# A change to a kernel

A Trainium2 kernel in raw Bass. Each change is traced through the code before it is run; then its result is given, and at the end why.

## The inputs

From the reference program:

~~~python
D_MODEL = 1024
BATCH = 1
SEQ = 512
DEPTH = 1
CHUNK = 64
HEAD_DIM = 64
N_HEADS_SB = 8
N_HEADS_CA = 8
D_SB = N_HEADS_SB * HEAD_DIM
D_CA = N_HEADS_CA * HEAD_DIM
D_MIX = D_SB + D_CA
QUERY_BLOCK = 128
LEFT_CHUNKS = 8
BAND = (LEFT_CHUNKS + 1) * CHUNK
REL_CLIP = 128
N_GROUPS = 4
EXPERTS_PER_GROUP = 8
TOP_K = 2
D_EXPERT = 256
LN_EPS = 1e-5
DEEPNORM_ALPHA = (2.0 * DEPTH) ** 0.25
DEEPNORM_BETA = (8.0 * DEPTH) ** -0.25
kernel_name = "hybrid_stickbreak_chunkrel_hmoe_deepnorm"
_drawn_inputs = setup_inputs
def setup_inputs(seed: int = 0) -> dict:
    key = jax.random.key(seed)
    ks = jax.random.split(key, 16)
    f32 = jnp.float32
    d = D_MODEL
    x = jax.random.normal(ks[0], (BATCH, SEQ, d), f32)
    w_in = jax.random.normal(ks[1], (DEPTH, d, 3 * D_SB + 3 * D_CA), f32) * d ** -0.5
    col_scale = jnp.concatenate([
        jnp.ones((2 * D_SB,), f32), jnp.full((D_SB,), DEEPNORM_BETA, f32),
        jnp.ones((2 * D_CA,), f32), jnp.full((D_CA,), DEEPNORM_BETA, f32)])
    w_in = w_in * col_scale
    w_out = jax.random.normal(ks[2], (DEPTH, D_MIX, d), f32) * D_MIX ** -0.5 * DEEPNORM_BETA
    rel_bias = jax.random.normal(ks[3], (DEPTH, N_HEADS_CA, 2 * REL_CLIP + 1), f32) * 0.1
    ln1_g = 1.0 + 0.01 * jax.random.normal(ks[4], (DEPTH, d), f32)
    ln1_b = 0.01 * jax.random.normal(ks[5], (DEPTH, d), f32)
    w_group = jax.random.normal(ks[6], (DEPTH, d, N_GROUPS), f32) * d ** -0.5
    b_group = 0.01 * jax.random.normal(ks[7], (DEPTH, N_GROUPS), f32)
    w_expert = jax.random.normal(ks[8], (DEPTH, N_GROUPS, d, EXPERTS_PER_GROUP), f32) * d ** -0.5
    b_expert = 0.01 * jax.random.normal(ks[9], (DEPTH, N_GROUPS, EXPERTS_PER_GROUP), f32)
    eshape = (DEPTH, N_GROUPS, EXPERTS_PER_GROUP)
    w_gate = jax.random.normal(ks[10], eshape + (d, D_EXPERT), f32) * d ** -0.5
    w_up = jax.random.normal(ks[11], eshape + (d, D_EXPERT), f32) * d ** -0.5 * DEEPNORM_BETA
    w_down = jax.random.normal(ks[12], eshape + (D_EXPERT, d), f32) * D_EXPERT ** -0.5 * DEEPNORM_BETA
    ln2_g = 1.0 + 0.01 * jax.random.normal(ks[13], (DEPTH, d), f32)
    ln2_b = 0.01 * jax.random.normal(ks[14], (DEPTH, d), f32)
    return {"x": x, "w_in": w_in, "w_out": w_out, "rel_bias": rel_bias,
            "ln1_g": ln1_g, "ln1_b": ln1_b, "w_group": w_group, "b_group": b_group,
            "w_expert": w_expert, "b_expert": b_expert, "w_gate": w_gate, "w_up": w_up,
            "w_down": w_down, "ln2_g": ln2_g, "ln2_b": ln2_b}
def setup_inputs(seed=0):
    import zlib
    import numpy as np
    out = dict(_drawn_inputs(seed))
    spreads = {}
    factors = {'rel_bias': 8.0,
     'ln1_g': 4.53,
     'ln1_b': 4.153,
     'b_group': 8.0,
     'b_expert': 8.0,
     'ln2_g': 5.481,
     'ln2_b': 5.744}
    for name, (base, spread) in spreads.items():
        noise = np.random.default_rng([zlib.crc32(name.encode()), seed]).standard_normal(out[name].shape)
        drawn = base * np.exp(spread * noise) if base else spread * noise
        out[name] = __import__('jax').numpy.asarray(drawn.astype(out[name].dtype))
    for name, factor in factors.items():
        out[name] = (out[name] * factor).astype(out[name].dtype)
    return out
~~~

## The kernel

This version passes the check below. Parts that the changes do not touch are left out, as marked.

~~~python
from contextlib import ExitStack
import concourse.bass as bass
from concourse import mybir
F32 = mybir.dt.float32
F32R = mybir.dt.float32r
BF16 = mybir.dt.bfloat16
I32 = mybir.dt.int32
ALU = mybir.AluOpType
ACT = mybir.ActivationFunctionType
AX = mybir.AxisListType
P = 128
NEG = -1e30
# ... lines 13 to 15 left out
ds = bass.ds
def build(nc, x, w_in, w_out, rel_bias, ln1_g, ln1_b, w_group, b_group, w_expert, b_expert,
          w_gate, w_up, w_down, ln2_g, ln2_b, out):
    DEPTH, D, _ = w_in.shape
    S = x.shape[1]
    T = S // P
    KD = D // P
    DH = 64
    D_SB = D // 2
    PAIRS_SB = D_SB // P
    PAIRS = D // P
# ... lines 27 to 29 left out
    G = w_group.shape[2]
    EG = w_expert.shape[3]
    E = G * EG
    F = w_gate.shape[4]
    FB = F // P
    ALPHA = (2.0 * DEPTH) ** 0.25
    SCALE = DH ** -0.5
    SLOTS = 64
    RING = 6
    EXPERT_ROUNDS = E // RING
    assert DEPTH == 1 and T == 4 and KD == 8 and E == 32 and FB == 2 and PAIRS_SB == 4
    CHUNKS_V = KD
    FIRST_QK = CHUNKS_V
    FIRST_OUT = FIRST_QK + 2 * PAIRS
    CHUNKS = FIRST_OUT + KD
    UNITS = T
    W = [(b + 1) * P for b in range(T)]
# ... lines 47 to 50 left out
    with ExitStack() as ctx:
        base = (nc.sbuf_base + 63) // 64 * 64
        top = [base]
        def at(name, shape, dt, offset):
            return nc.alloc_sbuf_tensor_at(name, shape, dt, offset=offset)
# ... lines 56 to 60 left out
        def sb(name, shape, dt=F32):
            t = at(name, shape, dt, top[0])
            top[0] += size(shape, dt)
            return t
# ... lines 65 to 72 stand in the diff
        eps = sb("eps", [P, 1])
        row_sum = sb("row_sum", [P, 2 * T])
        nmean = sb("nmean", [P, 2 * T])
# ... lines 76 to 78 left out
        y_rows_off = top[0]
        y_rows = sb("y_rows", [P, 2, D])
        squares = at("squares", [P, 2, D], F32, y_rows_off)
        xeT = sb("xeT", [P, 2, KD, SLOTS])
        silu_g = sb("silu_g", [P, 2, FB, SLOTS])
        hid = sb("hid", [P, 2, FB, SLOTS])
        idx_all = sb("idx_all", [SLOTS, 2, E], I32)
# ... lines 86 to 91 left out
        before = sb("before", [P, P], BF16)
# ... lines 93 to 128 left out
        arena = (top[0] + 63) // 64 * 64
        top[0] = arena
# ... lines 131 to 134 left out
        Z = sb("Z", [P, 2, 2, S])
# ... lines 136 to 142 left out
        raw = sb("raw", [P, 2, D])
        w_hi = sb("w_hi", [P, 2, D], F32R)
        w_lo = sb("w_lo", [P, 2, D], F32R)
        mask_off = top[0]
        yT_hi = sb("yT_hi", [P, KD, S], F32R)
        yT_lo = sb("yT_lo", [P, KD, S], F32R)
        arena_end = top[0]
        causal_off = top[0]
        causal = sb("causal", [P, S])
        at_rank = at("at_rank", [P, 2 * T, SLOTS], F32, causal_off)
        line = at("line", [HEADS_CA, LINE], F32, mask_off)
# ... lines 154 to 168 stand in the diff
        bank = ctx.enter_context(nc.psum_tensor("bank", [P, 8, 512], F32))
        SC = bank[:, 0:2, :]
        TR = [bank[:, 2, :], bank[:, 3, :]]
        PQ, PK = bank[:, 4, :], bank[:, 5, :]
        PV = bank[:, 6, 0:P]
# ... lines 174 to 180 stand in the diff
        s_mask = sem("s_mask")
        s_rb = sem("s_rb"); s_line = sem("s_line"); s_line_out = sem("s_line_out"); s_bias = sem("s_bias")
        s_bmask = sem("s_bmask")
# ... lines 184 to 187 left out
        s_pq = sem("s_pq"); s_pk = sem("s_pk"); s_q = sem("s_q"); s_k = sem("s_k")
# ... lines 189 to 197 left out
        s_pv = [sem("s_pv0"), sem("s_pv1")]
        s_y = sem("s_y"); s_yt = sem("s_yt"); s_yTh = sem("s_yTh"); s_yTl = sem("s_yTl")
        s_mix = sem("s_mix")
        s_vec = sem("s_vec"); s_vec2 = sem("s_vec2")
        s_res = sem("s_res"); s_mean = sem("s_mean"); s_centred = sem("s_centred"); s_sq = sem("s_sq")
        s_sqrt = sem("s_sqrt"); s_rstd = sem("s_rstd"); s_gain = sem("s_gain"); s_h = sem("s_h")
# ... lines 204 to 207 left out
        s_slots = sem("s_slots"); s_empty = sem("s_empty"); s_lower = sem("s_lower"); s_slotted = sem("s_slotted"); s_idx = sem("s_idx")
        s_xe0 = sem("s_xe0")
        s_w = [sem(f"s_w{r}") for r in range(RING)]
# ... lines 211 to 217 stand in the diff
        s_scaled = sem("s_scaled")
        s_res1 = sem("s_res1"); s_out = sem("s_out")
# ... lines 220 to 224 left out
        w_gate_v = w_gate.rearrange("l g e (p c) f -> p (l g e) (c f)", p=P)
        w_up_v = w_up.rearrange("l g e (p c) f -> p (l g e) (c f)", p=P)
        w_down_v = w_down.rearrange("l g e (b p) d -> p (l g e) b d", p=P)
        y_v = y_dram.rearrange("(k t p) d -> p k t d", k=2, p=P)
        def everywhere(row, n):
# ... lines 230 to 235 stand in the diff
        block = ctx.enter_context(nc.Block())
        @block.sync
        def _(sp):
            for t in range(T):
                sp.dma_start(hx[:, t, :], x_v[:, t, :]).then_inc(s_x[t], 16)
            def chunk_free(n):
                if not isinstance(n, int) or n >= 2:
                    sp.wait_ge(s_hi, n - 1)
                    sp.wait_ge(s_lo, n - 1)
            for n in range(CHUNKS_V):
                chunk_free(n)
                src = bass.AP(w_in_v.tensor, w_in_v[:, n, 2 * D_SB:2 * D_SB + 1].offset,
                              [[3 * D, P], [3 * D_SB, 2], [1, D_SB]])
# ... lines 249 to 258 left out
            for first_col, first_pair, pairs in ((0, 0, PAIRS_SB), (3 * D_SB, PAIRS_SB, PAIRS - PAIRS_SB)):
                with sp.Fori(0, pairs) as i:
                    for j in range(2):
                        chunk_free(FIRST_QK + 2 * first_pair + j + 2 * i)
                        sp.nop(nofuse=True)
                        src = w_in_v[:, :, ds(first_col + j * D_SB + P * i, P)]
                        sp.dma_start(raw[:, j, :].rearrange("p (c m) -> p c m", c=KD), src).then_inc(s_raw[j], 16)
                if first_pair == 0:
                    sp.dma_start(gain[:, :], everywhere(ln1_g[0], D)).then_inc(s_vec, 16)
                    sp.dma_start(shift[:, :], everywhere(ln1_b[0], D)).then_inc(s_vec, 16)
                    sp.dma_start(b_route[:, 0:G], everywhere(b_group[0], G)).then_inc(s_rw, 16)
                    sp.dma_start(b_route[:, G:], everywhere(b_expert[0], E)).then_inc(s_rw, 16)
                    with nc.allow_non_contiguous_dma(reason="router weights, once, short rows"):
                        sp.dma_start(w_route[:, :, 0:G], w_group[0].rearrange("(p c) g -> p c g", p=P)
                                     ).then_inc(s_rw, 16)
# ... lines 274 to 295 stand in the diff
                sp.wait_ge(s_h, t + 1)
# ... lines 297 to 304 stand in the diff
                    sp.nop(nofuse=True)
                    expert_weights(r, rd * RING + r)
# ... lines 307 to 312 stand in the diff
                with sp.Fori(1, n_passes) as ps:
                    with sp.Fori(0, E) as e:
                        sp.wait_ge(s_dn, E * ps + e)
                        sp.nop(nofuse=True)
                        expert_weights(0, e)
# ... lines 318 to 323 left out
            for t in range(T):
                sp.wait_ge(s_h, T + t + 1)
                sp.dma_start(out_v[:, t, :], hx[:, t, :]).then_inc(s_out, 16)
            sp.wait_ge(s_out, 16 * T)
        @block.gpsimd
        def _(pool):
# ... lines 330 to 338 left out
            pool.iota(iota_i[:, :], pattern=[[1, SLOTS]], base=0, channel_multiplier=0).then_inc(s_const, 1)
# ... lines 340 to 345 left out
            def low_part(n, slot):
                pool.wait_ge(s_hi, n + 1)
                nc.gpsimd.tensor_tensor(w_lo[:, slot, :], raw[:, slot, :], w_hi[:, slot, :].bitcast(F32),
                                        ALU.subtract).then_inc(s_lo, 1)
# ... lines 350 to 359 left out
            with pool.Fori(0, PAIRS_SB) as i:
# ... lines 361 to 363 left out
                low_part(FIRST_QK + 4 + 2 * i, 0)
                relu(i, 3)
# ... lines 366 to 375 stand in the diff
            pool.wait_ge(s_logit, T)
            pool.memset(xe[:, :, :], 0.0).then_inc(s_xe0, 1)
# ... lines 378 to 380 left out
            def get(q, n, e):
                nc.gpsimd.tensor_copy(idx_get[:, q:q + 1], idx_all[:, 0, ds(e, 1)]).then_inc(s_gidx, 1)
# ... lines 383 to 386 left out
                    in_offset=bass.IndirectOffsetOnAxis(ap=idx_get[:, q:q + 1], axis=0), bounds_check=S - 1,
                    oob_is_err=False).then_inc(s_get[q], 16)
# ... lines 389 to 395 stand in the diff
                    out=y_dram, out_offset=bass.IndirectOffsetOnAxis(ap=idx_put[:, q:q + 1], axis=0),
                    in_=y_rows[0:SLOTS, q, :], in_offset=None, bounds_check=2 * S - 1,
                    oob_is_err=False).then_inc(s_put[q], 16)
            get(0, 0, 0)
            get(1, 1, 1)
            def step(q, n, use, last=False):
                if not last:
                    pool.wait_ge(s_xeT, n + 1)
                    pool.nop(nofuse=True)
                    get(q, n + 2, n + 2)
                if not isinstance(n, int) or n >= 2:
                    pool.wait_ge(s_put[q], 16 * use)
                    pool.nop(nofuse=True)
                put(q, n, n)
# ... lines 410 to 416 left out
            for q in range(2):
                pool.wait_ge(s_put[q], 16 * (E // 2))
            pool.wait_ge(s_passes, 1)
            n_passes = pool.value_load(passes_i[0:1, 0:1], min_val=0, max_val=S // SLOTS)
            with pool.If(n_passes > 1):
                with pool.Fori(1, n_passes) as ps:
                    pool.wait_ge(s_idx, ps + 1)
                    pool.nop(nofuse=True)
                    with pool.Fori(0, E) as e:
                        n = E * ps + e
                        get(0, n, e)
                        put(0, n, e)
                        pool.wait_ge(s_put[0], 16 * n + (16 - 8 * E))
                        pool.nop(nofuse=True)
            with pool.Else():
                pool.nop(nofuse=True)
# ... lines 433 to 439 stand in the diff
            act.sem_inc(s_wlog, CREDIT_WLOG)
            act.sem_inc(s_scan, CREDIT_SCAN)
            for h in range(2):
                act.sem_inc(s_tr[h], CREDIT_TR)
                act.sem_inc(s_wT[h], CREDIT_WT)
                act.sem_inc(s_pv[h], CREDIT_PV)
            act.sem_inc(s_y, CREDIT_Y)
# ... lines 447 to 449 left out
            def high_part(n, slot, use, used=None):
                act.wait_ge(s_raw[slot], 16 * use + 16)
# ... lines 452 to 454 left out
                nc.scalar.activation(w_hi[:, slot, :], raw[:, slot, :], ACT.Copy).then_inc(s_hi, 1)
            def turned_x(c):
                act.wait_ge(s_xT, c + 1)
                nc.scalar.activation(xT_hi[:, c, :], bank[:, c, :], ACT.Copy).then_inc(s_xTh, 1)
# ... lines 459 to 469 left out
            for b in (4, 0, 2, 6):
                nc.scalar.activation(values[:, b % 4, (b // 4) * D_SB:(b // 4 + 1) * D_SB], bank[:, b, :],
                                     ACT.Copy).then_inc(s_vout_a, 1)
                if b == 4:
                    high_part(FIRST_QK + 1, 1, FIRST_QK // 2, (s_vused, CHUNKS_V))
            def k_high(i):
                act.wait_ge(s_pk, i + 1)
# ... lines 477 to 486 left out
            def weights_out(i, o, h=0):
                b, u = ORDER[o], unit(i, o)
                act.wait_ge(s_tr[h], u + 1 + CREDIT_TR)
                act.wait_ge(s_pv[h], u + CREDIT_PV)
                nc.scalar.activation(wT[:, h, 0:W[b]], TR[h][:, 0:W[b]], ACT.Copy).then_inc(s_wT[h], 1)
# ... lines 492 to 522 left out
            def soft_weights(i, o):
                b, u = ORDER[o], unit(i, o)
                act.wait_ge(s_nmx, u - UNITS * PAIRS_SB + 1)
# ... lines 526 to 569 left out
            for t in range(T):
                act.wait_ge(s_hT, t + 1)
                nc.scalar.activation(hT[:, 0:KD // 2, t * P:(t + 1) * P],
                                     bank[:, 2 * t, :].rearrange("p (c s) -> p c s", c=KD // 2), ACT.Copy
# ... lines 574 to 576 left out
            act.wait_ge(s_eexp, 1)
            nc.scalar.activation(eexp[:, :], edif[:, :], ACT.Exp).then_inc(s_eexp, 1)
            act.wait_ge(s_hst, 16 * T)
# ... lines 580 to 604 stand in the diff
        @block.vector
        def _(dve):
            dve.wait_ge(s_rb, 16)
# ... lines 608 to 611 left out
            for c in range(KD):
                dve.wait_ge(s_xTh, c + 1)
                nc.vector.tensor_tensor(xT_lo[:, c, :], bank[:, c, :], xT_hi[:, c, :].bitcast(F32),
                                        ALU.subtract).then_inc(s_xTl, 1)
# ... lines 616 to 620 left out
            nc.vector.tensor_scalar(iota_big[:, :], iota_f[:, 0:EG], BIG, None, ALU.add).then_inc(s_bmask, 1)
# ... lines 622 to 650 left out
            def weights_out(i, o, h=1):
                b, u = ORDER[o], unit(i, o)
                dve.wait_ge(s_tr[h], u + 1 + CREDIT_TR)
                dve.wait_ge(s_pv[h], u + CREDIT_PV)
# ... lines 655 to 657 left out
            def masked(i, o):
# ... lines 659 to 661 left out
                nc.vector.tensor_tensor(Z[:, b % 2, :, 0:W[b]], SC[:, :, 0:W[b]],
                                        causal[:, S - W[b]:].unsqueeze(1).broadcast_to([P, 2, W[b]]),
                                        ALU.add).then_inc(s_z, 1)
            def later_sum(i, o):
# ... lines 666 to 674 left out
                nc.vector.tensor_tensor(z, z, L[:, b % 2, :, 0:W[b]], ALU.subtract).then_inc(s_wlog, 1)
            def y_free(i):
                dve.wait_ge(s_yt, i + 1)
            def y_out(i, o):
                b, u = ORDER[o], unit(i, o)
                dve.wait_ge(s_pv[1], u + 1 + CREDIT_PV)
                if o == 0:
                    y_free(i)
                nc.vector.tensor_copy(y_pair[:, b, :], PV).then_inc(s_y, 1)
            def pair_out(i):
                dve.wait_ge(s_yt, i + 2)
                nc.vector.tensor_scalar(yT_hi[:, ds(i, 1), :].rearrange("p c s -> p (c s)"), YT, 1.0, None,
                                        ALU.mult).then_inc(s_yTh, 1)
                dve.wait_ge(s_yTh, i + 1)
                nc.vector.tensor_tensor(yT_lo[:, ds(i, 1), :].rearrange("p c s -> p (c s)"), YT,
                                        yT_hi[:, ds(i, 1), :].rearrange("p c s -> p (c s)").bitcast(F32),
                                        ALU.subtract).then_inc(s_yTl, 1)
# ... lines 692 to 714 left out
            def biased(i, o):
# ... lines 716 to 719 left out
                nc.vector.tensor_tensor(Z[:, b % 2, :, 0:W[b]], SC[:, :, 0:W[b]], heads, ALU.add).then_inc(s_z, 1)
# ... lines 721 to 729 left out
            def soft_y_out(i, o):
                b, u = ORDER[o], unit(i, o)
                dve.wait_ge(s_pv[1], u + 1 + CREDIT_PV)
# ... lines 733 to 735 left out
                nc.vector.tensor_tensor(y_pair[:, b, :].rearrange("p (h d) -> p h d", h=2),
                                        PV.rearrange("p (h d) -> p h d", h=2),
                                        pinv[:, o, :].unsqueeze(2).broadcast_to([P, 2, DH]),
                                        ALU.mult).then_inc(s_y, 1)
# ... lines 740 to 762 left out
            with dve.Fori(PAIRS_SB, PAIRS - 1) as i:
                softmax_pair(i, True)
            softmax_pair(PAIRS - 1, False)
            def mean(n):
                dve.wait_ge(s_res, n + 1)
                nc.vector.tensor_scalar(nmean[:, n:n + 1], row_sum[:, n:n + 1], -1.0 / D, None, ALU.mult
                                        ).then_inc(s_mean, 1)
            def scaled(n):
                t = n % T
                dve.wait_ge(s_sqrt, n + 1)
                nc.vector.reciprocal(rstd[:, n:n + 1], std[:, n:n + 1]).then_inc(s_rstd, 1)
                dve.wait_ge(s_rstd, n + 1)
                nc.vector.scalar_tensor_tensor(out=hx[:, t, :], in0=hx[:, t, :], scalar=rstd[:, n:n + 1],
                                               in1=gain[:, :], op0=ALU.mult, op1=ALU.mult).then_inc(s_gain, 1)
            dve.wait_ge(s_vec, 32)
            for t in range(T):
                dve.wait_ge(s_mix, t + 1)
                nc.vector.scalar_tensor_tensor(out=hx[:, t, :], in0=hx[:, t, :], scalar=ALPHA,
                                               in1=bank[:, 2 * t:2 * t + 2, :].rearrange("p b n -> p (b n)"),
                                               op0=ALU.mult, op1=ALU.add, accum_out=row_sum[:, t:t + 1]
                                               ).then_inc(s_res, 1)
                mean(t)
                if t >= 2:
                    scaled(t - 2)
            scaled(T - 2)
            scaled(T - 1)
# ... lines 789 to 830 left out
            nc.vector.tensor_tensor(edif[:, :], emax[:, 1, :], emax[:, 0, :], ALU.subtract).then_inc(s_eexp, 1)
# ... lines 832 to 850 left out
            def fill_slots(ps):
# ... lines 852 to 855 left out
                dve.wait_ge(s_slotted, ps + 1)
# ... lines 857 to 859 left out
                dve.wait_ge(s_empty, ps + 1)
                nc.vector.scalar_tensor_tensor(out=idx_all[:, :, :], in0=found, scalar=-1.0, in1=empty[:, :, :],
                                               op0=ALU.add, op1=ALU.add).then_inc(s_idx, 1)
# ... lines 863 to 871 left out
            then(nc.vector.tensor_scalar(esum[:, :], eexp[:, :], 1.0, None, ALU.add))
            then(nc.vector.reciprocal(einv[:, :], esum[:, :]))
            then(nc.vector.tensor_tensor(gate[:, 0, :], einv[:, :], gprob[:, :], ALU.mult))
            then(nc.vector.tensor_tensor(gate[:, 1, :], eexp[:, :], gate[:, 0, :], ALU.mult))
            def step(q, n):
                dve.wait_ge(s_xeT, n + 1)
                wait_gu(n)
                nc.vector.tensor_copy(xeT[:, q, :, :], XE).then_inc(s_xeTs, 1)
            def wait_gu(n):
                if not isinstance(n, int) or n >= 2:
# ... lines 882 to 909 stand in the diff
                    dve.wait_ge(s_put[0], 16 * E * ps + (-8 * E))
                    nc.vector.tensor_scalar(rank[:, :, :], rank[:, :, :], float(-SLOTS), None, ALU.add
                                            ).then_inc(s_lower, 1)
                    dve.wait_ge(s_lower, ps)
                    fill_slots(ps)
# ... lines 915 to 922 stand in the diff
            dve.wait_ge(s_vec2, 32)
            for t in range(T):
                dve.wait_ge(s_first[t], 32)
                n = T + t
                nc.vector.scalar_tensor_tensor(out=hx[:, t, :], in0=first_y[:, t, :], scalar=gate[:, 0, t:t + 1],
                                               in1=hx[:, t, :], op0=ALU.mult, op1=ALU.add).then_inc(s_res1, 1)
                dve.wait_ge(s_res1, t + 1)
                nc.vector.scalar_tensor_tensor(out=hx[:, t, :], in0=second_y[:, t, :], scalar=gate[:, 1, t:t + 1],
                                               in1=hx[:, t, :], op0=ALU.mult, op1=ALU.add,
                                               accum_out=row_sum[:, n:n + 1]).then_inc(s_res, 1)
                mean(n)
                if t >= 1:
                    scaled(n - 1)
            scaled(2 * T - 1)
        @block.tensor
        def _(pe):
            pe.wait_ge(s_ident, 2)
            for c in range(KD):
                for t in range(T):
                    if c == 0:
                        pe.wait_ge(s_x[t], 16)
                    mm = nc.tensor.transpose(bank[:, c, t * P:(t + 1) * P], hx[:, t, c * P:(c + 1) * P], ident[:, :])
                mm.then_inc(s_xT, 1)
# ... lines 946 to 949 left out
            for c in range(KD):
                pe.wait_ge(s_lo, c + 1)
                for g in range(2):
                    for t in range(T):
# ... lines 954 to 957 left out
                        mm = split_products(bank[:, 4 * g + t, :], xT_hi[:, c, a], xT_lo[:, c, a],
                                            w_hi[:, c % 2, n], w_lo[:, c % 2, n], c == 0, c == KD - 1)
                mm.then_inc(s_vused, 1)
            def project(dst, n, slot, cs, done):
                if cs.start == 0:
                    pe.wait_ge(s_lo, n + 1)
                for c in range(KD)[cs]:
                    w = slice(c * P, (c + 1) * P)
                    mm = split_products(dst, w_hi[:, slot, w], w_lo[:, slot, w], xT_hi[:, c, :], xT_lo[:, c, :],
                                        c == 0, c == KD - 1)
                if cs.stop == KD:
                    mm.then_inc(done, 1)
# ... lines 970 to 977 left out
            def scores(i, o):
# ... lines 979 to 983 left out
                for h in range(2):
                    q = q_both[:, h, b * P:(b + 1) * P]
                    nc.tensor.matmul(SC[:, h, 0:W[b]], q, k_hi[:, h, 0:W[b]], start=True, stop=False)
                    mm = nc.tensor.matmul(SC[:, h, 0:W[b]], q, k_lo[:, h, 0:W[b]], start=False, stop=True)
                mm.then_inc(s_sc, 1)
            def turn(i, o):
                b, u = ORDER[o], unit(i, o)
                pe.wait_ge(s_p, u + 1)
                for h in range(2):
                    pe.wait_ge(s_wT[h], u + CREDIT_WT)
                    for j in range(b + 1):
                        mm = nc.tensor.transpose(TR[h][:, j * P:(j + 1) * P], Z[:, b % 2, h, j * P:(j + 1) * P],
                                                 ident[:, :])
                    mm.then_inc(s_tr[h], 1)
            def combine(i, o):
                b, u = ORDER[o], unit(i, o)
                pe.wait_ge(s_y, u + CREDIT_Y)
                for h in range(2):
                    pe.wait_ge(s_wT[h], u + 1 + CREDIT_WT)
                    for j in range(b + 1):
                        v = values[:, j, ds(i * P + h * DH, DH)] if not isinstance(i, int) else \
                            values[:, j, i * P + h * DH:i * P + (h + 1) * DH]
                        mm = nc.tensor.matmul(PV[:, h * DH:(h + 1) * DH], wT[:, h, j * P:(j + 1) * P], v,
                                              start=(j == 0), stop=(j == b))
                    mm.then_inc(s_pv[h], 1)
            def turn_y(i):
                pe.wait_ge(s_y, unit(i + 1, 0) + CREDIT_Y)
                pe.wait_ge(s_yTl, i + 1)
                for t in range(T):
                    mm = nc.tensor.transpose(YT[:, t * P:(t + 1) * P], y_pair[:, t, :], ident[:, :])
                mm.then_inc(s_yt, 1)
# ... lines 1015 to 1047 left out
            for c in range(KD):
                pe.wait_ge(s_lo, FIRST_OUT + c + 1)
                if c == 0:
                    pe.wait_ge(s_yTl, PAIRS + 1)
                for t in range(T):
                    for j in range(2):
                        a = slice(t * P, (t + 1) * P)
                        n = slice(j * 512, (j + 1) * 512)
                        mm = split_products(bank[:, 2 * t + j, :], yT_hi[:, c, a], yT_lo[:, c, a],
                                            w_hi[:, c % 2, n], w_lo[:, c % 2, n], c == 0, c == KD - 1)
                    if c == KD - 1:
                        mm.then_inc(s_mix, 1)
                if c < KD - 1:
                    mm.then_inc(s_oused, 1)
            for t in range(T):
                pe.wait_ge(s_h, t + 1)
                for c in range(KD):
                    mm = nc.tensor.transpose(bank[:, 2 * t + c // 4, c % 4 * P:(c % 4 + 1) * P], hx[:, t, c::KD],
                                             ident[:, :])
                mm.then_inc(s_hT, 1)
            pe.wait_ge(s_rw, 16 * (3 + G))
            for t in range(T):
                pe.wait_ge(s_hTe_act, t + 1)
                pe.wait_ge(s_hTe_dve, t + 1)
                for c in range(KD):
                    mm = nc.tensor.matmul(bank[:, 0, t * (G + E):(t + 1) * (G + E)], hT[:, c, t * P:(t + 1) * P],
                                          w_route[:, c, :], start=(c == 0), stop=(c == KD - 1))
                mm.then_inc(s_logit, 1)
# ... lines 1076 to 1081 left out
            for t in range(T):
                mm = nc.tensor.matmul(bank[:, 2, 0:E], ones[:, :], chosen_b[:, t, :], start=(t == 0),
                                      stop=(t == T - 1))
            mm.then_inc(s_rank, 1)
            def slots(ps):
                pe.wait_ge(s_slots, ps + 1)
                for j in range(2 * T):
                    mm = nc.tensor.matmul(bank[0:SLOTS, 7, 0:2 * E], at_rank[:, j, :],
                                          ids_at[:, j, :, :].rearrange("p c e -> p (c e)"),
                                          start=(j == 0), stop=(j == 2 * T - 1))
                mm.then_inc(s_slotted, 1)
            slots(0)
            def turn_x(q, n, use):
                pe.wait_ge(s_get[q], 16 * use + 16)
                if not isinstance(n, int) or n > 0:
                    pe.wait_ge(s_xeTs, n)
                    pe.nop(nofuse=True)
                for c in range(KD):
                    mm = nc.tensor.transpose(XE[:, c, :], xe[:, q, c::KD], ident[0:SLOTS, 0:SLOTS])
                mm.then_inc(s_xeT, 1)
            def gate_up(q, n, r, use):
# ... lines 1103 to 1109 stand in the diff
                            mm = nc.tensor.matmul(GU[q][:, first + b, :], w[:, c, b * P:(b + 1) * P],
                                                  xeT[:, q, c, :], start=(c == 0), stop=(c == KD - 1))
# ... lines 1112 to 1142 stand in the diff
                    with pe.Fori(0, E) as e:
                        n = E * ps + e
                        turn_x(0, n, n - E + E // 2)
                        gate_up(0, n, 0, n - E + slot0_uses)
# ... lines 1147 to 1149 left out
_INS = ["x", "w_in", "w_out", "rel_bias", "ln1_g", "ln1_b", "w_group", "b_group", "w_expert", "b_expert",
        "w_gate", "w_up", "w_down", "ln2_g", "ln2_b"]
def kernel(**inputs):
# ... lines 1153 to 1157 left out
    for name in _INS:
        a = np.ascontiguousarray(inputs[name])
        arrays[f"in_{name}"] = a
        args.append(nc.dram_tensor(f"in_{name}", a.shape, F32, kind="ExternalInput").ap())
# ... lines 1162 to 1164 left out
~~~

## The check

Each version is built for the chip and then run in the instruction-level simulator with its race detector on. The run must end, and the outputs must be finite and agree with the reference within bounds. A version can fail by a data race, a semaphore race, a deadlock, NaN or inf, wrong values, a read of memory that it has not written, or a refusal by the build. The simulator fills memory that was never written with NaN and refuses most reads of bytes that still belong to an earlier tile.

## Change 1, to the kernel above

~~~diff
--- before.py
+++ after.py
@@ -65,8 +65,10 @@
         def sem(name):
             return ctx.enter_context(nc.semaphore(name))
         hx = sb("hx", [P, T, D])
+        gain_off = top[0]
         gain = sb("gain", [P, D])
         shift = sb("shift", [P, D])
+        down_hi = at("down_hi", [P, FB, D], F32R, gain_off)
         w_route = sb("w_route", [P, KD, G + E])
         b_route = sb("b_route", [P, G + E])
         ident = sb("ident", [P, P])
@@ -154,15 +156,21 @@
         rb = at("rb", [HEADS_CA, REL], F32, mask_off + 4096)
         assert top[0] <= nc.sbuf_usable_end, (top[0], nc.sbuf_usable_end)
         SLOT = (2 * KD * F + FB * D) * 4
-        gate_w, up_w, down_w = [], [], []
+        gate_w, up_w, down_w, down_lo = [], [], [], []
         for r in range(RING):
             o = arena + r * SLOT
             gate_w.append(at(f"gate_w{r}", [P, KD, F], F32, o))
             up_w.append(at(f"up_w{r}", [P, KD, F], F32, o + KD * F * 4))
             down_w.append(at(f"down_w{r}", [P, FB, D], F32, o + 2 * KD * F * 4))
+            down_lo.append(at(f"down_lo{r}", [P, FB, D], F32R, o + 2 * KD * F * 4))
+        last_slot = arena + (RING - 1) * SLOT
+        gain2 = at("gain2", [P, D], F32, last_slot)
+        shift2 = at("shift2", [P, D], F32, last_slot + D * 4)
         xe_off = arena + RING * SLOT
         xe = at("xe", [SLOTS, 2, D], F32, xe_off)
-        assert xe_off + 2 * D * 4 <= arena_end
+        hid_both_off = xe_off + 2 * D * 4
+        hid_both = at("hid_both", [P, 2, FB, 2 * SLOTS], F32R, hid_both_off)
+        assert hid_both_off + 4 * FB * SLOTS * 4 <= arena_end
         hT = at("hT", [P, KD, S], F32, arena_end - KD * S * 4)
         first_y = at("first_y", [P, T, D], F32, arena)
         second_y = at("second_y", [P, T, D], F32, arena + T * D * 4)
@@ -174,7 +182,7 @@
         YT = bank[:, 7, :]
         XE = bank[:, 6, :].rearrange("p (c s) -> p c s", c=KD)
         GU = [bank[:, 4 + i, 0:2 * FB * SLOTS].rearrange("p (j s) -> p j s", s=SLOTS) for i in range(2)]
-        DN = [bank[0:SLOTS, 2 * i:2 * i + 2, :] for i in range(2)]
+        DN = [bank[:, 2 * i:2 * i + 2, :] for i in range(2)]
         s_x = [sem(f"s_x{t}") for t in range(T)]
         s_ident = sem("s_ident")
         s_const = sem("s_const")
@@ -211,7 +219,8 @@
         s_gidx = sem("s_gidx"); s_pidx = sem("s_pidx")
         s_get = [sem("s_get0"), sem("s_get1")]
         s_xeT = sem("s_xeT"); s_xeTs = sem("s_xeTs")
-        s_gu = sem("s_gu"); s_silu = sem("s_silu"); s_hid = sem("s_hid")
+        s_gu = sem("s_gu"); s_silu = sem("s_silu"); s_prod = sem("s_prod")
+        s_hid_hi = sem("s_hid_hi"); s_hid = sem("s_hid"); s_dhi = sem("s_dhi"); s_dlo = sem("s_dlo")
         s_dn = sem("s_dn"); s_ya = sem("s_ya"); s_yd = sem("s_yd")
         s_put = [sem("s_put0"), sem("s_put1")]; s_all = sem("s_all")
         s_first = [sem(f"s_first{t}") for t in range(T)]
@@ -230,6 +239,7 @@
             return bass.AP(row.tensor, row.offset, [[0, P], [1, n]])
         def unit(i, o):
             return UNITS * i + o
+        slot0_uses = (E + RING - 1) // RING
         ORDER = list(range(T - 1, -1, -1))
         CREDIT_TR, CREDIT_WT, CREDIT_PV, CREDIT_Y = 2, 1, 1, 1
         CREDIT_WLOG, CREDIT_SCAN, CREDIT_Z = 2, 1, 1
@@ -274,22 +284,32 @@
                         for g in range(G):
                             sp.dma_start(w_route[:, :, G + g * EG:G + (g + 1) * EG],
                                          w_expert[0, g].rearrange("(p c) e -> p c e", p=P)).then_inc(s_rw, 16)
+            def expert_matrix(r, e, which):
+                one = slice(e, e + 1) if isinstance(e, int) else ds(e, 1)
+                if which == 0:
+                    sp.dma_start(gate_w[r][:, :, :].rearrange("p c f -> p (c f)"),
+                                 w_gate_v[:, one, :].rearrange("p e n -> p (e n)")).then_inc(s_w[r], 16)
+                elif which == 1:
+                    sp.dma_start(up_w[r][:, :, :].rearrange("p c f -> p (c f)"),
+                                 w_up_v[:, one, :].rearrange("p e n -> p (e n)")).then_inc(s_w[r], 16)
+                else:
+                    sp.dma_start(down_w[r][:, :, :],
+                                 w_down_v[:, one, :, :].rearrange("p e b d -> p (e b) d")).then_inc(s_w[r], 16)
+            def expert_weights(r, e):
+                for which in range(3):
+                    expert_matrix(r, e, which)
             for n in range(FIRST_OUT, CHUNKS):
                 chunk_free(n)
                 sp.dma_start(raw[:, n % 2, :], w_out_v[:, n - FIRST_OUT, :]).then_inc(s_raw[n % 2], 16)
-            def expert_weights(r, e):
-                one = slice(e, e + 1) if isinstance(e, int) else ds(e, 1)
-                sp.dma_start(gate_w[r][:, :, :].rearrange("p c f -> p (c f)"),
-                             w_gate_v[:, one, :].rearrange("p e n -> p (e n)")).then_inc(s_w[r], 16)
-                sp.dma_start(up_w[r][:, :, :].rearrange("p c f -> p (c f)"),
-                             w_up_v[:, one, :].rearrange("p e n -> p (e n)")).then_inc(s_w[r], 16)
-                sp.dma_start(down_w[r][:, :, :],
-                             w_down_v[:, one, :, :].rearrange("p e b d -> p (e b) d")).then_inc(s_w[r], 16)
-            sp.wait_ge(s_pk, PAIRS)
-            sp.wait_ge(s_pv[1], PAIRS * UNITS + CREDIT_PV)
-            sp.wait_ge(s_y, PAIRS * UNITS + CREDIT_Y)
-            for r in range(4):
-                expert_weights(r, r)
+                done = n - FIRST_OUT - 1
+                if done == 0:
+                    sp.wait_ge(s_pk, PAIRS)
+                    sp.wait_ge(s_pv[1], PAIRS * UNITS + CREDIT_PV)
+                    sp.wait_ge(s_y, PAIRS * UNITS + CREDIT_Y)
+                if done >= 0:
+                    expert_matrix(done // 3, done // 3, done % 3)
+            for m in range(KD - 1, 3 * 4):
+                expert_matrix(m // 3, m // 3, m % 3)
             sp.wait_ge(s_mix, T)
             expert_weights(4, 4)
             for t in range(T):
@@ -297,8 +317,6 @@
                 sp.dma_start(h_v[:, t, :], hx[:, t, :]).then_inc(s_hst, 16)
             sp.wait_ge(s_logit, T)
             expert_weights(5, 5)
-            sp.dma_start(gain[:, :], everywhere(ln2_g[0], D)).then_inc(s_vec2, 16)
-            sp.dma_start(shift[:, :], everywhere(ln2_b[0], D)).then_inc(s_vec2, 16)
             with sp.Fori(1, EXPERT_ROUNDS) as rd:
                 for r in range(RING):
                     sp.wait_ge(s_dn, rd * RING + (r - RING + 1))
@@ -307,6 +325,9 @@
             for e in range(RING * EXPERT_ROUNDS, E):
                 sp.wait_ge(s_dn, e - RING + 1)
                 expert_weights(e % RING, e)
+            sp.wait_ge(s_dn, (E // RING - 1) * RING + RING)
+            sp.dma_start(gain2[:, :], everywhere(ln2_g[0], D)).then_inc(s_vec2, 16)
+            sp.dma_start(shift2[:, :], everywhere(ln2_b[0], D)).then_inc(s_vec2, 16)
             sp.wait_ge(s_passes, 1)
             n_passes = sp.value_load(passes_i[0:1, 0:1], min_val=0, max_val=S // SLOTS)
             with sp.If(n_passes > 1):
@@ -366,10 +387,10 @@
                 low_part(FIRST_QK + 5 + 2 * i, 1)
             for n in range(FIRST_QK + 4 + 2 * PAIRS_SB, CHUNKS):
                 low_part(n, n % 2)
-            def shifted(n):
+            def shifted(n, vector=shift):
                 t = n % T
                 pool.wait_ge(s_gain, n + 1)
-                nc.gpsimd.tensor_tensor(hx[:, t, :], hx[:, t, :], shift[:, :], ALU.add).then_inc(s_h, 1)
+                nc.gpsimd.tensor_tensor(hx[:, t, :], hx[:, t, :], vector[:, :], ALU.add).then_inc(s_h, 1)
             pool.wait_ge(s_vec, 32)
             for n in range(T):
                 shifted(n)
@@ -389,7 +410,6 @@
             def put(q, n, e):
                 nc.gpsimd.tensor_copy(idx_put[:, q:q + 1], idx_all[:, 1, ds(e, 1)]).then_inc(s_pidx, 1)
                 pool.wait_ge(s_pidx, n + 1)
-                pool.wait_ge(s_ya, n + 1)
                 pool.wait_ge(s_yd, n + 1)
                 pool.nop(nofuse=True)
                 pool.indirect_dma_start(
@@ -433,7 +453,7 @@
             pool.sem_inc(s_all, 1)
             pool.wait_ge(s_vec2, 32)
             for n in range(T, 2 * T):
-                shifted(n)
+                shifted(n, shift2)
         @block.scalar
         def _(act):
             nc.scalar.preload_act_table_set("natural_log_exp_and_others")
@@ -580,25 +600,49 @@
             act.wait_ge(s_hT, T)
             for t in range(T):
                 nc.scalar.activation(hx[:, t, :], hx[:, t, :], ACT.Copy, scale=ALPHA).then_inc(s_scaled, 1)
-            def step(q, n, put_uses):
+            def down_high(n, r, use):
+                act.wait_ge(s_w[r], 48 * use + 48)
+                if not isinstance(n, int) or n >= 1:
+                    act.wait_ge(s_dn, n)
+                else:
+                    act.wait_ge(s_h, T)
+                nc.scalar.activation(down_hi[:, :, :], down_w[r][:, :, :], ACT.Copy).then_inc(s_dhi, 1)
+            def silu(q, n):
                 act.wait_ge(s_gu, n + 1)
+                if not isinstance(n, int) or n >= 2:
+                    act.wait_ge(s_prod, n - 1)
                 nc.scalar.activation(silu_g[:, q, :, :], GU[q][:, 0:FB, :], ACT.Silu).then_inc(s_silu, 1)
+            def rows_low(q, n, put_uses):
                 act.wait_ge(s_dn, n + 1)
                 if not isinstance(n, int) or n >= 2:
                     act.wait_ge(s_put[q], 16 * put_uses)
-                nc.scalar.activation(y_rows[0:SLOTS, q, 0:512], DN[q][:, 0, :], ACT.Copy).then_inc(s_ya, 1)
+                nc.scalar.activation(y_rows[0:SLOTS, q, :].rearrange("p (j n) -> p j n", j=2),
+                                     DN[q][SLOTS:2 * SLOTS, :, :], ACT.Copy).then_inc(s_ya, 1)
+            def step(n, r, q, use, put_uses, more=True):
+                if more:
+                    silu(1 - q, n + 1)
+                rows_low(q, n, put_uses)
+                if more:
+                    down_high(n + 1, r, use)
             act.wait_ge(s_scaled, T)
-            step(0, 0, 0)
-            step(1, 1, 0)
-            with act.Fori(1, E // 2) as m:
-                step(0, 2 * m, m)
-                step(1, 2 * m + 1, m)
+            down_high(0, 0, 0)
+            silu(0, 0)
+            for n in range(RING):
+                step(n, (n + 1) % RING, n % 2, (n + 1) // RING, n // 2)
+            with act.Fori(1, EXPERT_ROUNDS) as rd:
+                for r in range(RING):
+                    step(rd * RING + r, (r + 1) % RING, r % 2, rd + (r + 1) // RING, rd * (RING // 2) + r // 2)
+            for n in range(RING * EXPERT_ROUNDS, E):
+                step(n, (n + 1) % RING, n % 2, (n + 1) // RING, n // 2, more=n + 1 < E)
             act.wait_ge(s_passes, 1)
             n_passes = act.value_load(passes_i[0:1, 0:1], min_val=0, max_val=S // SLOTS)
             with act.If(n_passes > 1):
                 with act.Fori(1, n_passes) as ps:
                     with act.Fori(0, E) as e:
-                        step(0, E * ps + e, E * ps + e + (-E // 2))
+                        n = E * ps + e
+                        down_high(n, 0, n - E + slot0_uses)
+                        silu(0, n)
+                        rows_low(0, n, n + (-E // 2))
             with act.Else():
                 act.nop(nofuse=True)
             centre_and_root(T)
@@ -882,28 +926,43 @@
                     dve.wait_ge(s_gu, n - 1)
             def finish(q, n):
                 dve.wait_ge(s_silu, n + 1)
+                if not isinstance(n, int) or n >= 2:
+                    dve.wait_ge(s_dn, n - 1)
                 nc.vector.tensor_tensor(hid[:, q, :, :], silu_g[:, q, :, :], GU[q][:, FB:, :], ALU.mult
-                                        ).then_inc(s_hid, 1)
-            def rows_out(q, n, put_uses):
-                dve.wait_ge(s_dn, n + 1)
-                if not isinstance(n, int) or n >= 2:
-                    dve.wait_ge(s_put[q], 16 * put_uses)
-                nc.vector.tensor_copy(y_rows[0:SLOTS, q, 512:], DN[q][:, 1, :]).then_inc(s_yd, 1)
+                                        ).then_inc(s_prod, 1)
+                dve.wait_ge(s_prod, n + 1)
+                nc.vector.tensor_scalar(hid_both[:, q, :, 0:SLOTS], hid[:, q, :, :], 1.0, None, ALU.mult
+                                        ).then_inc(s_hid_hi, 1)
+                dve.wait_ge(s_hid_hi, n + 1)
+                nc.vector.tensor_tensor(hid_both[:, q, :, SLOTS:], hid[:, q, :, :],
+                                        hid_both[:, q, :, 0:SLOTS].bitcast(F32), ALU.subtract).then_inc(s_hid, 1)
+            def down_low(n, r):
+                dve.wait_ge(s_dhi, n + 1)
+                nc.vector.tensor_tensor(down_lo[r][:, :, :], down_w[r][:, :, :], down_hi[:, :, :].bitcast(F32),
+                                        ALU.subtract).then_inc(s_dlo, 1)
+            def rows_out(q, n):
+                dve.wait_ge(s_ya, n + 1)
+                rows = y_rows[0:SLOTS, q, :].rearrange("p (j n) -> p j n", j=2)
+                nc.vector.tensor_tensor(rows, rows, DN[q][0:SLOTS, :, :], ALU.add).then_inc(s_yd, 1)
+            def expert_step(n, r, q, left=2):
+                if left >= 1:
+                    finish(1 - q, n + 1)
+                if left >= 2:
+                    step(q, n + 2)
+                rows_out(q, n)
+                if left >= 1:
+                    down_low(n + 1, r)
             step(0, 0)
-            for n in range(2):
-                finish(n, n)
-                step(1 - n, n + 1)
-                rows_out(n, n, 0)
-            with dve.Fori(1, E // 2 - 1) as m:
-                for q in range(2):
-                    finish(q, 2 * m + q)
-                    step(1 - q, 2 * m + (q + 1))
-                    rows_out(q, 2 * m + q, m)
-            finish(0, E - 2)
-            step(1, E - 1)
-            rows_out(0, E - 2, E // 2 - 1)
-            finish(1, E - 1)
-            rows_out(1, E - 1, E // 2 - 1)
+            down_low(0, 0)
+            step(1, 1)
+            finish(0, 0)
+            for n in range(RING):
+                expert_step(n, (n + 1) % RING, n % 2)
+            with dve.Fori(1, EXPERT_ROUNDS) as rd:
+                for r in range(RING):
+                    expert_step(rd * RING + r, (r + 1) % RING, r % 2)
+            for n in range(RING * EXPERT_ROUNDS, E):
+                expert_step(n, (n + 1) % RING, n % 2, left=E - 1 - n)
             n_passes = dve.value_load(passes_i[0:1, 0:1], min_val=0, max_val=S // SLOTS)
             with dve.If(n_passes > 1):
                 with dve.Fori(1, n_passes) as ps:
@@ -915,8 +974,9 @@
                     with dve.Fori(0, E) as e:
                         n = E * ps + e
                         step(0, n)
+                        down_low(n, 0)
                         finish(0, n)
-                        rows_out(0, n, n + (-E // 2))
+                        rows_out(0, n)
             with dve.Else():
                 dve.nop(nofuse=True)
             dve.wait_ge(s_scaled, T)
@@ -1103,7 +1163,7 @@
                 pe.wait_ge(s_w[r], 48 * use + 48)
                 pe.wait_ge(s_xeTs, n + 1)
                 if not isinstance(n, int) or n >= 2:
-                    pe.wait_ge(s_hid, n - 1)
+                    pe.wait_ge(s_prod, n - 1)
                 for w, first in ((gate_w[r], 0), (up_w[r], FB)):
                     for b in range(FB):
                         for c in range(KD):
@@ -1112,31 +1172,35 @@
                 mm.then_inc(s_gu, 1)
             def down(q, n, r):
                 pe.wait_ge(s_hid, n + 1)
+                pe.wait_ge(s_dlo, n + 1)
                 if not isinstance(n, int) or n >= 2:
-                    pe.wait_ge(s_ya, n - 1)
                     pe.wait_ge(s_yd, n - 1)
                 for j in range(2):
+                    cols = slice(j * 512, (j + 1) * 512)
                     for b in range(FB):
-                        mm = nc.tensor.matmul(DN[q][:, j, :], hid[:, q, b, :], down_w[r][:, b, j * 512:(j + 1) * 512],
-                                              start=(b == 0), stop=(b == FB - 1))
+                        nc.tensor.matmul(DN[q][:, j, :], hid_both[:, q, b, :], down_hi[:, b, cols],
+                                         start=(b == 0), stop=False)
+                        mm = nc.tensor.matmul(DN[q][:, j, :], hid_both[:, q, b, :], down_lo[r][:, b, cols],
+                                              start=False, stop=(b == FB - 1))
                 mm.then_inc(s_dn, 1)
-                return mm
             pe.wait_ge(s_passes, 1)
             turn_x(0, 0, 0)
-            def expert_step(r, n, q, use, round_, more):
-                gate_up(q, n, r, round_)
-                if more:
-                    turn_x(1 - q, n + 1, use)
+            gate_up(0, 0, 0, 0)
+            turn_x(1, 1, 0)
+            def expert_step(n, r, q, use, round_, left=2):
+                if left >= 1:
+                    gate_up(1 - q, n + 1, (r + 1) % RING, round_ + (r + 1) // RING)
+                if left >= 2:
+                    turn_x(q, n + 2, use)
                 down(q, n, r)
             for r in range(RING):
-                expert_step(r, r, r % 2, (r + 1) // 2, 0, True)
+                expert_step(r, r, r % 2, (r + 2) // 2, 0)
             with pe.Fori(1, EXPERT_ROUNDS) as rd:
                 for r in range(RING):
-                    expert_step(r, rd * RING + r, r % 2, rd * (RING // 2) + (r + 1) // 2, rd, True)
+                    expert_step(rd * RING + r, r, r % 2, rd * (RING // 2) + (r + 2) // 2, rd)
             for n in range(RING * EXPERT_ROUNDS, E):
-                expert_step(n % RING, n, n % 2, (n + 1) // 2, n // RING, n + 1 < E)
+                expert_step(n, n % RING, n % 2, (n + 2) // 2, n // RING, left=E - 1 - n)
             n_passes = pe.value_load(passes_i[0:1, 0:1], min_val=0, max_val=S // SLOTS)
-            slot0_uses = (E + RING - 1) // RING
             with pe.If(n_passes > 1):
                 with pe.Fori(1, n_passes) as ps:
                     slots(ps)
~~~

### Trace

1. The diff in order, without judgement.
- `down_hi` ([P, 2, 1024] F32R) is laid at `gain_off`, over `gain` and `shift`.
- `down_lo[r]` aliases `down_w[r]`. `gain2`/`shift2` lie at the start of slot 5. `hid_both` follows `xe`.
- `DN` becomes all 128 partitions of banks 0-1 and 2-3. New semaphores are `s_prod`, `s_hid_hi`, `s_dhi`, `s_dlo`.
- sync: expert matrices 0 to 6 are interleaved with the w_out chunks. The ln2 vectors go to `gain2`/`shift2` after `s_dn` 30.
- gpsimd: `shifted` takes a vector and the second norm passes `shift2`. `put` drops its `s_ya` wait.
- scalar: `down_high`, `silu`, `rows_low`, on a six-step ring.
- vector: hi/lo split of `hid`, `down_low`, and `rows_out` as an add.
- tensor: `gate_up` runs one expert ahead, and `down` is a split product.

2. Sizes of the overlays. `gain` and `shift` are 4096 bytes each per partition; `down_hi` is 2*1024*4 = 8192, exactly both. A slot is (2*8*256 + 2*1024)*4 = 24576 bytes. `hid_both` is 2*2*128*4 = 2048, equal to 4*FB*SLOTS*4. The arena must reach 147456 + 8192 + 2048 = 157696 bytes. Its full contents are left out, so the assert cannot be summed here.

3. Early expert loads: can they hit live bytes? `raw`, `w_hi`, `w_lo` (24576) and `yT_hi`, `yT_lo` (32768) end the arena, so `raw` starts at `arena_end` - 57344. If the assert holds, that is at least arena + 100352, above the 98304 bytes of slots 0 to 3. Scores, PV and `y_pair` writes are covered by the moved waits on `s_pk`, `s_pv[1]` and `s_y`. The last `turn_y` reads `y_pair` after `s_y`, and at n = FIRST_OUT+1 sync no longer has evidence that it finished. Where `y_pair` lies is in left-out lines, so this stays undecided.

4. Does `down_hi` overwrite `gain` or `shift` while norm 1 needs them? `down_high(0)` runs `act.wait_ge(s_h, T)`. `s_h` = 4 follows all four `shifted` adds, each of which waits on `s_gain`. Norm 1 is finished with both vectors.

5. Reuse of the single `down_hi`. `down_high(n)` waits `s_dn >= n`, so down(n-1) is complete; that matmul group waited `s_dlo >= n`, so the vector read of the earlier contents is complete too. For n = 1: `s_dn` 1, which itself needed `s_dlo` 1. For n = 31: `s_dn` 31. Ordered throughout.

6. Start-up trip, looking for a cycle. PE: turn_x 0, gate_up 0, turn_x 1, gate_up 1 (`s_xeTs` 2), turn_x 2, down 0. DVE: step 0, down_low 0 (`s_dhi` 1), step 1, finish 0, then finish 1, step 2, rows_out 0, down_low 1. ACT: down_high 0, silu 0, silu 1, rows_low 0, down_high 1. gpsimd fetches 2 after `s_xeT` 1, so turn_x 2 can run before put 0. down 0 needs `s_hid` 1 and `s_dlo` 1, both before anything that needs it. rows_out 0 needs `s_ya` 1 after `s_dn` 1, and put 0 needs `s_yd` 1. Fetch 3 comes after put 0, and DVE step 3 comes after rows_out 0. No cycle.

7. Middle trip n = 8 (rd 1, r 2). gate_up(9) uses slot 3, round 1: `s_w[3]` 96, loaded once `s_dn` >= 6+3-5 = 4, meaning down(3) left the slot. turn_x(0, 10) has use 3+2 = 5, `s_get[0]` 96, the sixth fetch of q 0. down_high(9) waits `s_w[3]` 48*1+48 = 96. rows_low(8) waits `s_put[0]` 16*4 = 64, the four earlier even puts. All agree. At r = 5, `round_ + 1` and `rd + 1` select slot 0 of the next round.

8. Last trips. n = 30: left = 1, so finish 31, rows_out 30, down_low 31. n = 31: rows_out only. On ACT, `more` is false at n = 31. Counts end at `s_dn` 32, `s_dhi` 32, `s_prod` 32. Extra passes use slot 0, whose first 32 experts used it 6 times (0, 6, ..., 30); `slot0_uses` = (32+5)//6 = 6, matching `n - E + slot0_uses`.

9. PSUM and buffers. down(n) waits `s_yd >= n-1`; rows_out(n-2) follows `s_ya`, so both readers of `DN[q]` are done. DVE and ACT read `DN[q]` in sequence. `GU[q]` is rewritten after `s_prod >= n-1`, and `s_prod` follows silu. `silu_g` reuse waits `s_prod`; `hid_both` reuse waits `s_dn >= n-1`. Dropping `s_ya` from `put` is closed by `dve.wait_ge(s_ya, n + 1)` before the add.

10. Product layout. `hid_both[:, q, b, :]` has 128 columns: hi in 0-63, lo in 64-127. PSUM rows 0-63 hold hi times (dhi+dlo), rows 64-127 lo times the same. ACT copies the low rows to partitions 0-63 of SBUF and DVE adds `DN[q][0:SLOTS]`: one PSUM input, one SBUF input. PSUM writes come from TensorE only, in groups opened by `start=(b == 0)` per bank. The Trainium skill's page "PSUM — Partial Sum Buffer" limits an output to one 2 KiB bank; each is 512 fp32. `down_low` writes in place over `down_w[r]` element for element in fp32 `tensor_tensor`. Values are right.

11. `gain2`/`shift2`: is slot 5 free? Experts 5, 11, 17, 23, 29 use it. The wait is `s_dn` (5-1)*6+6 = 30, so down(29) is complete and nothing reloads slot 5. `first_y` and `second_y` end at arena + 32768, below 122880.

12. Who reads `gain2`? The second norm on gpsimd calls `shifted(n, shift2)`. On vector, the closing loop calls `scaled(n - 1)` and `scaled(2 * T - 1)`. The function is printed, lies in no hunk, and takes no vector: `in1=gain[:, :], op0=ALU.mult, op1=ALU.mult`. No changed line names `gain2` except its allocation and its DMA. So norm 2 still reads `gain`.

13. What do those bytes hold then? sync's load of `ln2_g` into `gain` was removed. The last writer of `gain_off` is `down_high` of the last expert, and `gain` covers `down_hi[:, 0, :]`: row p of that expert's down matrix, rounded to F32R. These entries are about 256**-0.5 * 8**-0.25, near 0.037, random in sign and different in each partition. The proper gain is about 5.481 in every partition. The normalised rows thus come out near 0.04 in size plus the right shift.

14. Could another detector speak first? DVE waited `s_dhi` for that write in `down_low`, so the read is ordered. The bytes were written and are finite. This raw kernel reads overlaid names throughout, so no unwritten byte is met.

15. Weighing. The wrong gain reaches every output element on every schedule, with one pass or several. The `y_pair` placement is only possible and undecidable from the printed lines, and the arena sum is unseen. The forecast is a run that ends with finite outputs far from the reference, caused by `scaled` multiplying by down-projection weights.

Verdict before the run: it gives wrong values (chance of passing: 3 in 100).

### Result

The version read memory that it had not written, or went out of bounds.

~~~text
RuntimeError: Attempt to read data for sbuf tensor gain_50 (id: 7) accessed memory that's potentially conflicting with
  - down_hi_52 (line 55, 
~~~

## Trying a fix

Step 12 found this fault: `scaled` in norm 2 still reads `gain`. The message's `gain_50` (id 7) is that read, and `down_hi_52` is the overlay written there last; the text is cut after "line 55". The repair tried here makes both closing-loop calls multiply by `gain2`.

~~~diff
--- before.py
+++ after.py
@@ -812,5 +812,5 @@
                 nc.vector.tensor_scalar(nmean[:, n:n + 1], row_sum[:, n:n + 1], -1.0 / D, None, ALU.mult
                                         ).then_inc(s_mean, 1)
-            def scaled(n):
+            def scaled(n, vector=gain):
                 t = n % T
                 dve.wait_ge(s_sqrt, n + 1)
@@ -818,5 +818,5 @@
                 dve.wait_ge(s_rstd, n + 1)
                 nc.vector.scalar_tensor_tensor(out=hx[:, t, :], in0=hx[:, t, :], scalar=rstd[:, n:n + 1],
-                                               in1=gain[:, :], op0=ALU.mult, op1=ALU.mult).then_inc(s_gain, 1)
+                                               in1=vector[:, :], op0=ALU.mult, op1=ALU.mult).then_inc(s_gain, 1)
             dve.wait_ge(s_vec, 32)
             for t in range(T):
@@ -993,6 +993,6 @@
                 mean(n)
                 if t >= 1:
-                    scaled(n - 1)
-            scaled(2 * T - 1)
+                    scaled(n - 1, gain2)
+            scaled(2 * T - 1, gain2)
         @block.tensor
         def _(pe):
~~~

Norm 1 keeps `gain` through the default, and norm 2 reads `gain2` behind `dve.wait_ge(s_vec2, 32)`, so no late read meets `down_hi`. Its load follows `s_dn` 30, after the last use of slot 5, and no count or space changes. What remains is a fault hidden behind the refusal, such as a race on left-out overlays or an output bound. The refused read comes late, so most of the kernel had probably run already. Chance of passing: 90 in 100.

The patched version passed the check.

The run confirms that norm 2's read of `gain` was the fault and shows no second one on the simulated schedule; the patched version was not run on a chip. The patch cures the fault: `scaled` now multiplies by `ln2_g` at both closing calls. It adds no wait and gives up no overlap or part of the change. No other call of `scaled` needs `gain2`, since the others printed belong to norm 1.

## Why change 1 failed

The check's own sentence decides the case: most reads of bytes that still belong to an earlier tile are refused, this one among them. Before the change `gain` had bytes of its own, and sync loaded `ln2_g` into it again before norm 2. The change took away both.

A chip would be harmed too (not run). By the code, the norm would be scaled by down-projection weights of roughly 0.037, instead of a gain near 5.481.

The trace in hindsight. Steps 12 and 13 reached the cause. Step 14 went wrong. It argued that the read is ordered, the bytes are written and finite, and "This raw kernel reads overlaid names throughout, so no unwritten byte is met".

That tested only for unwritten memory and left out the other half of the check's sentence, on bytes that still belong to an earlier tile. It also took the existing overlays as a precedent. Several new aliases are written under the name that is later read: `down_hi` and `down_lo` by their own instructions, `shift2` (and, with the patch, `gain2`) by their own DMAs. `gain` after `down_hi` has no such write. The refusal therefore comes before any comparison, and step 15 and the verdict should have forecast a refused read instead of wrong values.

The open `y_pair` question of step 3 concerns lines that the repair leaves unchanged. The patched version has them too, and its run reports no fault there.

To carry over. When a change lays a new buffer over an old one and moves a reload to a new name, list every read of the old name that can come after the overlay's write, and find a write of those bytes under the old name between that write and the read. Where there is none, forecast a refused read in this simulator, which refuses most such reads, even if the bytes are finite and ordered.
